# A change to a kernel

A Trainium2 kernel in Tile. Each change is traced through the code before it is run; then its result is given, and at the end why.

## The inputs

From the reference program:

~~~python
D_MODEL = 2048
BATCH = 1
SEQ = 256
DEPTH = 1
DEC_BATCH = 1
DEC_SEQ = 32
PAST_LEN = 512
CHUNK = 64
D_POOL = 1024
POOL_WINDOWS = (2, 4, 8, 16)
N_POOL_GROUPS = 4
POOL_GROUP = D_POOL // N_POOL_GROUPS
POOL_HIST = max(POOL_WINDOWS) - 1
D_SSD = 2048
SSD_HEAD_DIM = 64
SSD_HEADS = D_SSD // SSD_HEAD_DIM
SSD_GROUPS = 2
HEADS_PER_GROUP = SSD_HEADS // SSD_GROUPS
D_STATE = 128
SSD_CONV = 4
CONV_DIM = D_SSD + 2 * SSD_GROUPS * D_STATE
D_MIX = D_POOL + D_SSD
D_IN_PROJ = D_POOL + D_SSD + CONV_DIM + SSD_HEADS
D_FF = 5632
FFN_CONV = 3
EPS = 1e-6
kernel_name = "pool_ssd_hybrid_streaming_step"
_drawn_inputs = setup_inputs
def setup_inputs(seed: int = 0) -> dict:
    key = jax.random.key(seed)
    ks = jax.random.split(key, 32)
    f32 = jnp.float32
    nrm = lambda k, shape, sc: jax.random.normal(k, shape, f32) * sc
    gain = lambda k, shape: 1.0 + 0.1 * jax.random.normal(k, shape, f32)
    dt0 = jnp.exp(jax.random.uniform(ks[10], (DEPTH, SSD_HEADS), f32, np.log(1e-3), np.log(1e-1)))
    return {
        "x_prompt": nrm(ks[0], (BATCH, SEQ, D_MODEL), 1.0),
        "x_sample": nrm(ks[1], (DEC_BATCH, DEC_SEQ, D_MODEL), 1.0),
        "cache_pool": nrm(ks[2], (DEPTH, DEC_BATCH, POOL_HIST, D_POOL), 1.0),
        "state_ssd_conv": nrm(ks[3], (DEPTH, DEC_BATCH, SSD_CONV - 1, CONV_DIM), 1.0),
        "state_ssd": nrm(ks[4], (DEPTH, DEC_BATCH, SSD_HEADS, SSD_HEAD_DIM, D_STATE), 0.1),
        "state_ffn_conv": nrm(ks[5], (DEPTH, DEC_BATCH, FFN_CONV - 1, 2 * D_FF), 1.0),
        "norm_mix_pre": gain(ks[6], (DEPTH, D_MODEL)),
        "w_in": nrm(ks[7], (DEPTH, D_MODEL, D_IN_PROJ), D_MODEL ** -0.5),
        "w_pool": nrm(ks[8], (DEPTH, N_POOL_GROUPS, POOL_GROUP, POOL_GROUP), POOL_GROUP ** -0.5),
        "pool_scale": gain(ks[9], (DEPTH, D_POOL)),
        "ssd_conv_w": nrm(ks[11], (DEPTH, SSD_CONV, CONV_DIM), SSD_CONV ** -0.5),
        "ssd_conv_b": nrm(ks[12], (DEPTH, CONV_DIM), 0.02),
        "ssd_dt_bias": dt0 + jnp.log(-jnp.expm1(-dt0)),
        "ssd_a_log": jnp.log(jax.random.uniform(ks[13], (DEPTH, SSD_HEADS), f32, 1.0, 16.0)),
        "ssd_d": gain(ks[14], (DEPTH, SSD_HEADS)),
        "ssd_norm": gain(ks[15], (DEPTH, D_SSD)),
        "w_out": nrm(ks[16], (DEPTH, D_MIX, D_MODEL), D_MIX ** -0.5),
        "norm_mix_post": gain(ks[17], (DEPTH, D_MODEL)),
        "norm_ffn_pre": gain(ks[18], (DEPTH, D_MODEL)),
        "w_up": nrm(ks[19], (DEPTH, D_MODEL, 2 * D_FF), D_MODEL ** -0.5),
        "ffn_conv_w": nrm(ks[20], (DEPTH, FFN_CONV, 2 * D_FF), FFN_CONV ** -0.5),
        "ffn_conv_b": nrm(ks[21], (DEPTH, 2 * D_FF), 0.02),
        "w_down": nrm(ks[22], (DEPTH, D_FF, D_MODEL), D_FF ** -0.5),
        "norm_ffn_post": gain(ks[23], (DEPTH, D_MODEL)),
    }
def setup_inputs(seed=0):
    import zlib
    import numpy as np
    out = dict(_drawn_inputs(seed))
    spreads = {}
    factors = {'ffn_conv_b': 3.462}
    for name, (base, spread) in spreads.items():
        noise = np.random.default_rng([zlib.crc32(name.encode()), seed]).standard_normal(out[name].shape)
        drawn = base * np.exp(spread * noise) if base else spread * noise
        out[name] = __import__('jax').numpy.asarray(drawn.astype(out[name].dtype))
    for name, factor in factors.items():
        out[name] = (out[name] * factor).astype(out[name].dtype)
    return out
~~~

## The kernel

This version passes the check below. Parts that the changes do not touch are left out, as marked.

~~~python
from contextlib import ExitStack
import concourse.bass as bass
import concourse.tile as tile
from concourse import mybir
from concourse._compat import with_exitstack
from concourse.masks import make_identity
F32 = mybir.dt.float32
F32R = mybir.dt.float32r
AF = mybir.ActivationFunctionType
ALU = mybir.AluOpType
AX = mybir.AxisListType
PSUM = bass.MemoryType.PSUM
DRAM = bass.MemoryType.DRAM
P = 128
TC = {"schedule_with_timeline_sim": True}
D_MODEL = 2048
NP_ = 256
NS = 32
NT = NP_ + NS
D_POOL = 1024
D_SSD = 2048
CONV = 2560
HEADS = 32
D_FF = 5632
EPS = 1e-6
KD = D_MODEL // P
NX = D_SSD // P
NF = D_FF // P
NXC = CONV // P
NU = D_POOL // P
BLK = ((0, P), (P, P), (NP_, NS))
WINDOWS = (2, 4, 8, 16)
HALF = NF // 2
MW = 416
EVAC = 100
XS_RATE = (0, 0, 1, 0, 1, 0, 1, 0)
Z_RATE = (1, 0, 1, 1, 0, 1, 1, 0)
TAIL = NT - P
# ... lines 39 to 76 left out
):
    nc = tc.nc
    act, dve, pool, pe, sp = nc.scalar, nc.vector, nc.gpsimd, nc.tensor, nc.sync
    def rows(ap):
        return ap.rearrange("o (t p) -> (o t) p", p=P)
    def rows3(ap):
        return ap.rearrange("o r (t p) -> (o r t) p", p=P)
    def rows4(ap):
        return ap.rearrange("o b r (t p) -> (o b r t) p", p=P)
    const = ctx.enter_context(tc.tile_pool(name="const", bufs=1))
    wpool = ctx.enter_context(tc.tile_pool(name="wpool", bufs=4))
    apool = ctx.enter_context(tc.tile_pool(name="apool", bufs=16))
    bpool = ctx.enter_context(tc.tile_pool(name="bpool", bufs=20))
    acc_ps = ctx.enter_context(tc.tile_pool(name="acc_ps", bufs=5, space=PSUM))
    aux_ps = ctx.enter_context(tc.tile_pool(name="aux_ps", bufs=3, space=PSUM))
    dram = ctx.enter_context(tc.tile_pool(name="dram", bufs=1, space=DRAM))
    def aux(shape, name):
        return aux_ps.tile(shape, F32, tag="aux", name=name)
    def atile(name):
        return apool.tile([P, 2, NT], F32R, tag="a", name=name)
    def btile(name):
        return bpool.tile([P, NT], F32, tag="b", name=name)
    def split_from(a, src, scale=None):
        if scale is None:
            act.activation(a[:, 0, :], src, AF.Copy)
            dve.tensor_tensor(a[:, 1, :], src, a[:, 0, :].bitcast(F32), op=ALU.subtract)
        else:
            return (
                act.activation(a[:, 0, :], src, AF.Copy, scale=scale),
                dve.scalar_tensor_tensor(
                    a[:, 1, :], src, scale, a[:, 0, :].bitcast(F32), op0=ALU.mult, op1=ALU.subtract
                ),
            )
    ahead = [0]
    def fetch_w(view, kb, nk, c0, nc_):
        raw = wpool.tile([P, nk, nc_], F32, tag="raw", name="raw")
        with tc.high_priority(offset=ahead[0]):
            sp.dma_start(out=raw, in_=view[:, kb : kb + nk, c0 : c0 + nc_])
        return raw
    def split_w(raw, kb, nk, nc_, after=()):
        out = []
        step = min(nk, 1024 // nc_)
        for k in range(0, nk, step):
            n = min(step, nk - k)
            hi = wpool.tile([P, n, nc_], F32R, tag="hi", name="whi")
            lo = wpool.tile([P, n, nc_], F32R, tag="lo", name="wlo")
# ... lines 123 to 130 left out
    def split_narrow(raw, kb, nk, nc_, after):
        both = xin.tile([P, nk, 2, nc_], F32R, tag="both", bufs=2, name="both")
        with ExitStack() as order:
            order.enter_context(tc.high_priority(offset=ahead[0]))
            for ins in after:
                order.enter_context(tc.issue_after(ins.ins))
            act.activation(both[:, :, 0, :], raw, AF.Copy)
            dve.tensor_tensor(both[:, :, 1, :], raw, both[:, :, 0, :].bitcast(F32), op=ALU.subtract)
        return [(kb + k, both[:, k, :, :].rearrange("p r c -> p (r c)")) for k in range(nk)]
    def mm3(out, wh, wl, a, start, stop):
        pe.matmul(out, wh, a[:, 0, :], start=start, stop=False)
        pe.matmul(out, wh, a[:, 1, :], start=False, stop=False)
        pe.matmul(out, wl, a[:, 0, :], start=False, stop=stop)
    def project(view, groups, acts, ksplit, before=None, done=None, spare=(), hold=(), behind=None):
        n_all = sum(-(-w // P) for _, w in groups)
        accs = [acc_ps.tile([P, NT], F32, tag="acc", name="acc") for m in range(n_all - len(spare))]
        accs.extend(spare)
        k_first, k_last = ksplit[0][0], ksplit[-1][0] + ksplit[-1][1] - 1
        after = before(*ksplit[0]) if before else None
        for i, (kb, n) in enumerate(ksplit):
            raws = [fetch_w(view, kb, n, c0, w) for c0, w in groups]
            nxt = None
            if before and i + 1 < len(ksplit):
                nxt = before(*ksplit[i + 1])
            m0 = 0
            for raw, (c0, w) in zip(raws, groups):
                if w < P:
                    for k, both in split_narrow(raw, kb, n, w, after or ()):
                        o = accs[m0][: 2 * w, :]
                        pe.matmul(o, both, acts[k][:, 0, :], start=k == k_first, stop=False)
                        pe.matmul(o, both, acts[k][:, 1, :], start=False, stop=k == k_last)
                    continue
                parts = split_w(raw, kb, n, w, ((after or ()) if m0 else ()) + (hold if i else ()))
                for q, part in enumerate(parts):
                    for m in range(w // P):
                        c = slice(m * P, (m + 1) * P)
                        with ExitStack() as order:
                            if behind and part[-1][0] == k_last and m0 + m + 1 == n_all:
                                order.enter_context(tc.issue_after(behind[-1].ins))
                            for k, hi, lo in part:
                                mm3(accs[m0 + m], hi[:, c], lo[:, c], acts[k], k == k_first, k == k_last)
                        if done and i + 1 == len(ksplit) and q + 1 == len(parts):
                            done(m0 + m, accs[m0 + m])
                m0 += w // P
            after = nxt
        return accs
    def blocks_out(d, t, src, pool_):
        s = pool_.tile([P, NT], F32, tag="blocks", bufs=1, name="blocks")
        dve.transpose(s, src)
        dv = d[:, t * P : (t + 1) * P].rearrange("(j r) (i f) -> i r j f", r=32, f=32)
        for i in range(4):
            sp.dma_start(out=dv[i], in_=s[32 * i : 32 * (i + 1), :].rearrange("r (j f) -> r j f", f=32))
    K16 = [(0, 8), (8, 8)]
    ident = const.tile([P, P], F32, name="ident")
    make_identity(nc, ident)
    ones = const.tile([P, P], F32, name="ones")
    pool.memset(ones, 1.0)
    tri = const.tile([P, P], F32, name="tri")
# ... lines 189 to 191 left out
    eps_t = const.tile([P, 1], F32, name="eps_t")
    pool.memset(eps_t, EPS)
    warm = const.tile([P, 1], F32, name="warm")
    tc.keep_in_program_order(act.activation(warm, eps_t, AF.Copy))
    rec = const.tile([P, 16], F32, name="rec")
    for t in range(16):
        pool.memset(rec[:, t : t + 1], 1.0 / (t + 1))
    scan_one = const.tile([HEADS, NT], F32, name="scan_one")
# ... lines 200 to 202 left out
    sel = const.tile([HEADS, 2], F32, name="sel")
    pick = const.tile([HEADS, NX], F32, name="pick")
# ... lines 205 to 207 left out
    sel64 = const.tile([HEADS, 2, 64], F32, name="sel64")
    dve.tensor_copy(sel64, sel.unsqueeze(2).broadcast_to([HEADS, 2, 64]))
    NE = 4
    ebuf = []
    for i in range(NE):
        e = const.tile([P, 326], F32, name=f"ebuf{i}")
# ... lines 214 to 216 left out
    xin = start.enter_context(tc.tile_pool(name="xin", bufs=1))
    g0_in = xin.tile([KD, P], F32, name="g0_in")
    act.dma_start(out=g0_in, in_=rows(norm_mix_pre))
    pb_in = xin.tile([108, P], F32, name="pb_in")
# ... lines 221 to 224 left out
    xt = xin.tile([P, 2, D_MODEL], F32, name="xt")
    xs_ = xin.tile([NS, D_MODEL], F32, name="xs_")
    xpv = x_prompt.rearrange("o (b p) d -> p (o b) d", p=P)
    pa_in = xin.tile([124, P], F32, name="pa_in")
# ... lines 229 to 232 left out
    pc_in = xin.tile([120, P], F32, name="pc_in")
    pool.dma_start(out=pc_in, in_=rows4(cache_pool))
    hp = const.tile([HEADS, 3], F32, name="hp")
    for i, v in enumerate((ssd_dt_bias, ssd_a_log, ssd_d)):
        pool.dma_start(out=hp[:, i : i + 1], in_=v.rearrange("o h -> h o"))
    pf_in = xin.tile([NF * 2, 6, P], F32, name="pf_in")
# ... lines 239 to 243 left out
    def columns(src, n, name):
        o = const.tile([P, n], F32, name=name)
        p_ = aux([P, n], "pt")
        pe.transpose(p_, src, ident[:n, :n])
        dve.tensor_copy(o, p_)
        return o
    g_mix_pre = columns(g0_in, KD, "g0")
    xn = []
    xT = xin.tile([P, KD, NT], F32, name="xT")
    xT_d = dram.tile([P, KD, NT], F32, name="xT_d")
# ... lines 254 to 269 left out
    def parameters():
# ... lines 271 to 273 left out
        g_ffn_post = pb[:, 92:108]
        pa = columns(pa_in, 124, "pa")
        pah = const.tile([P, 100], F32, name="pah")
        act.activation(pah, pa[:, 0:100], AF.Copy, scale=0.5)
        p_scale = pa[:, 100:108]
        g_ssd = const.tile([P, NX], F32, name="g_ssd")
        act.activation(g_ssd, pa[:, 108:124], AF.Copy, scale=0.5)
        pc = columns(pc_in, 120, "pc")
        pf = const.tile([P, 6, NF * 2], F32, name="pf")
# ... lines 283 to 289 left out
    def first_in(kb, n):
        if kb == 12:
            prm.extend(parameters())
        return input_tiles(kb, n)
    win = w_in.rearrange("o (k p) c -> p (o k) c", p=P)
    O_Z, O_X = D_POOL, D_POOL + D_SSD
    O_B, O_C, O_DT = O_X + D_SSD, O_X + D_SSD + 256, O_X + CONV
# ... lines 297 to 300 left out
    ssum = xin.tile([P, 3], F32, name="ssum")
    pool.memset(ssum, 1.0)
    junk = xin.tile([P, D_MODEL], F32, name="junk")
# ... lines 304 to 306 left out
    rs = xin.tile([P, 3], F32, name="rs")
    act.activation(rs, ssum, AF.Sqrt, bias=eps_t, scale=1.0 / D_MODEL)
    dve.reciprocal(rs, rs)
    p_ = aux([P, NT], "prs")
# ... lines 311 to 314 left out
    rstd = const.tile([P, NT], F32, tag="spread", bufs=3, name="rstd")
    dve.tensor_copy(rstd, p_)
    pb, pah, g_mix_post, g_ffn_pre, g_ffn_post, pa, p_scale, g_ssd, pc, pf = prm
    start.close()
    mixer = ExitStack()
    mp = mixer.enter_context(tc.tile_pool(name="mixer", bufs=1))
    sc_stage = const.tile([P, 2, 3, NXC], F32, name="sc_stage")
    np_stage = const.tile([P, 2, 15, NU], F32, name="np_stage")
# ... lines 323 to 327 left out
    def conv_in(i, p_):
        e = ebuf[n_conv[0] % NE]
        n_conv[0] += 1
        with tc.high_priority(offset=EVAC):
            dve.tensor_tensor(e[:, 3:259], p_[:, :NP_], rstd[:, :NP_], op=ALU.mult)
            dve.tensor_tensor(e[:, 262:294], p_[:, NP_:], rstd[:, NP_:], op=ALU.mult)
        pool.tensor_copy(e[:, 259:262], hist_c[:, :, i])
        return e
    def conv_out(i, e, out):
# ... lines 337 to 339 left out
        c = mp.tile([P, 291], F32, tag="conv", bufs=2, name="conv")
# ... lines 341 to 345 left out
        th = mp.tile([P, 291], F32, tag="tanh", bufs=2, name="tanh")
# ... lines 347 to 349 left out
    v = mp.tile([HEADS, NT], F32, tag="z", bufs=4, name="v")
    dve.tensor_tensor(v, first[4][:HEADS, :], rstd[:HEADS, :], op=ALU.mult)
    v_lo = mp.tile([HEADS, NT], F32, tag="sq", bufs=2, name="v_lo")
# ... lines 353 to 357 left out
    def htile(name, n=NT, tag=None):
        return mp.tile([HEADS, n], F32, tag=tag or name, name=name, bufs={"z": 4}.get(tag, 2) if tag else 1)
# ... lines 360 to 362 left out
    act.activation(e_, e_, AF.Exp, scale=-1.0)
# ... lines 364 to 383 left out
    g = mp.tile([HEADS, 4, MW], F32, tag="m", bufs=2, name="g")[:, 0, :]
# ... lines 385 to 393 left out
    g_d = dram.tile([HEADS, MW], F32, name="g_d")
# ... lines 395 to 399 left out
    tok = mp.tile([P, 3, 2, HEADS], F32, name="tok")
    tokd = const.tile([P, 3, HEADS], F32, name="tokd")
    for b, (o, go) in enumerate(((0, 0), (P, 256), (TAIL, MW - P))):
        p_ = aux([P, 3, HEADS], "ptok")
# ... lines 404 to 413 left out
    p_ = aux([P, 2 * NX], "phv")
    pe.matmul(p_, sel64.rearrange("h r q -> h (r q)"), hv, start=True, stop=True)
    dcol = const.tile([P, 2 * NX], F32, name="dcol")
# ... lines 417 to 422 left out
    b_d = dram.tile([NT, 2 * P], F32, name="b_d")
    cbt = mp.tile([P, 2, MW], F32, name="cbt")
# ... lines 425 to 427 left out
        p_ = aux([P, MW], "pcb")
# ... lines 429 to 439 left out
    xs = []
    ready = []
    def ssd_first(q):
        gb = mp.tile([P, 4, MW], F32, tag="gb", bufs=2, name="gb")
        sp.dma_start(out=gb, in_=g_d[4 * q : 4 * q + 4, :].unsqueeze(0).broadcast_to([P, 4, MW]))
        h0 = mp.tile([P, 2 * P], F32, tag="h0", bufs=2, name="h0")
# ... lines 446 to 450 left out
        h0t = mp.tile([P, 2, P], F32, tag="h0t", bufs=2, name="h0t")
        dve.transpose(h0t.rearrange("p i c -> p (i c)"), h0)
        ce = mp.tile([P, 4, NS], F32, tag="ce", bufs=2, name="ce")
# ... lines 454 to 457 left out
    def ssd_quad(q):
# ... lines 459 to 462 left out
        xk = mp.tile([P, 3, 2 * P], F32, tag="xk", bufs=1, name="xk")
# ... lines 464 to 466 left out
        xw = mp.tile([P, 3, 2 * P], F32, tag="xw", bufs=2, name="xw")
# ... lines 468 to 471 left out
        m = mp.tile([P, 4, MW], F32, tag="m", bufs=2, name="m")
# ... lines 473 to 478 left out
        act.activation(m, m, AF.Exp, scale=-1.0)
# ... lines 480 to 501 left out
        for i in range(2):
            t = 2 * q + i
            dve.scalar_tensor_tensor(xs[t], xs[t], dcol[:, t : t + 1], ys[i], op0=ALU.mult, op1=ALU.add)
    def token_sums(p_, sq, first_, last_, pin=False):
        for b, o in enumerate((0, P, NT - P)):
            ins = pe.matmul(
                p_[:, b : b + 1], sq[:, o : o + P], ones[:, 0:1],
                start=first_ and b == 0, stop=last_ and b == 2, skip_group_check=True,
            )
            if pin:
                tc.keep_in_program_order(ins)
    def token_rstd(p_, scale, name):
        o = const.tile([P, 3], F32, tag="trs", bufs=2, name=name)
        act.activation(o, p_[:, 0:3], AF.Sqrt, bias=eps_t, scale=scale)
        dve.reciprocal(o, o)
        return o
    spread_last = []
    def spread(rs, name, pin=False, out=None):
        p_ = aux([P, NT], name) if out is None else out
        for b, (o, n) in enumerate(BLK):
            ins = pe.matmul(
                p_[:, o : o + n], rs[:, b : b + 1].broadcast_to([P, P]), ident[:, P - n :], start=True, stop=True
            )
            spread_last[:] = [ins]
            if pin:
                tc.keep_in_program_order(ins)
        return p_
    def rstd_all(sq, scale, name):
        p_ = aux([P, 4], "psum_t")
        token_sums(p_, sq, True, True)
        return spread(token_rstd(p_, scale, name), name)
    def copy_out(p_, pool_, name):
        o = pool_.tile([P, NT], F32, tag="spread", bufs=3, name=name)
        act.activation(o, p_, AF.Copy)
        return o
    def sq_add(accum, src, pool_, first_):
        if first_:
            act.activation(accum, src, AF.Square)
        else:
            q = pool_.tile([P, NT], F32, tag="sq", bufs=2, name="sq")
            act.activation(q, src, AF.Square)
            pool.tensor_tensor(accum, accum, q, op=ALU.add)
    gsum = [mp.tile([P, NT], F32, tag="gsum", bufs=2, name="gsum") for _ in range(2)]
    zs = {}
    def gate_in(t, p_):
        z = mp.tile([P, NT], F32, tag="z", bufs=4, name="z")
        with tc.high_priority(offset=EVAC):
            dve.tensor_tensor(z, p_, rstd, op=ALU.mult)
        zs[t] = z
    def gate_silu(t):
        th = mp.tile([P, NT], F32, tag="tanh", bufs=2, name="tanh_z")
        act.activation(th, zs[t], AF.Tanh, scale=0.5)
        dve.scalar_tensor_tensor(zs[t], th, 1.0, zs[t], op0=ALU.add, op1=ALU.mult)
    def gate_mul(t):
        dve.tensor_tensor(xs[t], xs[t], zs[t], op=ALU.mult)
        sq_add(gsum[t // 8], xs[t], mp, t % 8 == 0)
    def xs_evac(i, ps):
        for j in range(2):
            xs_in[2 * i + j] = conv_in(2 * i + j, ps[j])
    def xs_conv(i):
        for j in range(2):
            o = btile("xs")
            conv_out(2 * i + j, xs_in[2 * i + j], o)
            blocks_out(xs_d, 2 * i + j, o, mp)
            xs.append(o)
    xs_d = dram.tile([NT, D_SSD], F32, name="xs_d")
# ... lines 568 to 571 left out
    rg = []
    def run_quads(n):
        for _ in range(n):
            if quads and 2 * quads[0] + 1 < len(xs):
                done[0] = 2 * quads[0] + 1
                ssd_quad(quads.pop(0))
    def run_gates():
        while gates and gates[0] in zs and gates[0] <= done[0]:
            gate_mul(gates.pop(0))
# ... lines 581 to 585 left out
    for i in range(NX // 2):
# ... lines 587 to 595 left out
        if i == 4:
            assert gates[0] >= 8
            rg.append(copy_out(rstd_all(gsum[0], 0.25 / 1024, "rg0"), const, "rg0_"))
        if i > 4:
            for t in range(3 * i - 15, min(8, 3 * i - 12)):
                dve.tensor_tensor(xs[t], xs[t], rg[0], op=ALU.mult)
    run_quads(NX)
    run_gates()
    assert not gates and not quads
    def state_out(stage, n, outs, pool_):
        for s in range(2):
            p_ = aux([n, P], "pso")
            pe.transpose(p_, stage[:, s, :], ident)
            o = pool_.tile([P, P], F32, tag="so", bufs=2, name="so")
            act.activation(o[:n, :], p_, AF.Copy)
            sp.dma_start(out=outs[s], in_=o[:n, :])
    ups = [project(win, [(768, 256)], xn, K16)]
    rg.append(copy_out(rstd_all(gsum[1], 0.25 / 1024, "rg1"), const, "rg1_"))
    mixer.close()
    outp = ExitStack()
    op_ = outp.enter_context(tc.tile_pool(name="outp", bufs=1))
    ubuf = []
    for i in range(4):
        e = op_.tile([P, 350], F32, name=f"ubuf{i}")
# ... lines 620 to 625 left out
    def pool_in(i, p_):
        u = u_of[i] = ubuf[n_u[0] % 4]
        n_u[0] += 1
        with tc.high_priority(offset=EVAC):
            dve.tensor_tensor(u[:, 15:271], p_[:, :NP_], rstd[:, :NP_], op=ALU.mult)
            dve.tensor_tensor(u[:, 286:318], p_[:, NP_:], rstd[:, NP_:], op=ALU.mult)
        pool.tensor_copy(u[:, 271:286], hist_u[:, :, i])
    def pool_tile(i):
        u = u_of[i]
        w = WINDOWS[i // 2]
        pool.tensor_copy(
            np_stage[:, :, :, i], u[:, 256:350].rearrange("p (s c) -> p s c", c=47)[:, :, 0:15]
        )
        cur, k = u, 1
        while k < w:
            s = op_.tile([P, 318], F32, tag="win", bufs=3, name="win")
            dve.tensor_tensor(s[:, 2 * k - 1 :], cur[:, 2 * k - 1 : 318], cur[:, k - 1 : 318 - k], op=ALU.add)
            cur, k = s, 2 * k
        dve.scalar_tensor_tensor(
            cur[:, 15 : 14 + w], cur[:, 15 : 14 + w], float(w), rec[:, : w - 1], op0=ALU.mult, op1=ALU.mult
        )
        d = op_.tile([P, NT], F32, tag="dpool", bufs=2, name="dpool")
        dve.scalar_tensor_tensor(d[:, :NP_], cur[:, 15:271], 1.0 / w, u[:, 15:271], op0=ALU.mult, op1=ALU.subtract)
        dve.scalar_tensor_tensor(d[:, NP_:], cur[:, 286:318], 1.0 / w, u[:, 286:318], op0=ALU.mult, op1=ALU.subtract)
        a = op_.tile([P, 2, NT], F32R, tag="du", bufs=4, name="du")
        split_from(a, d)
        uin[i] = a
    wpv = w_pool.rearrange("o g (k p) c -> p (o g k) c", p=P)
    def pool_group(i):
        raw = fetch_w(wpv, 2 * i, 2, 0, 256)
        wq = split_w(raw, 0, 2, 256)[0]
        for j in range(2):
            o = acc_ps.tile([P, NT], F32, tag="acc", name="acc")
            c = slice(j * P, (j + 1) * P)
            for k, hi, lo in wq:
                mm3(o, hi[:, c], lo[:, c], uin[2 * i + k], k == 0, k == 1)
            a = op_.tile([P, 2, NT], F32R, name=f"mixp{2 * i + j}")
            split_from(a, o, p_scale[:, 2 * i + j : 2 * i + j + 1])
            mix[2 * i + j] = a
    for n, i in enumerate((3, 2, 1, 0)):
        ps = ups.pop() if n == 0 else project(win, [(256 * i, 256)], xn, K16)
        for j in range(2):
            pool_in(2 * i + j, ps[j])
        for t in range(8 + 2 * n, 10 + 2 * n):
            dve.tensor_tensor(xs[t], xs[t], rg[1], op=ALU.mult)
# ... lines 671 to 674 left out
    for t in range(NX):
        a = atile("mixs")
        split_from(a, xs[t], g_ssd[:, t : t + 1])
        mix[NU + t] = a
        if t == 3:
# ... lines 680 to 682 left out
    xT = op_.tile([P, KD, NT], F32, name="xT2")
    x1 = []
    msum = op_.tile([P, NT], F32, name="msum")
# ... lines 686 to 688 left out
    def mix_out(p_):
# ... lines 690 to 693 left out
        else:
            q = op_.tile([P, NT], F32, name=f"msq{m}")
            with tc.high_priority(offset=400):
                act.activation(q, p_, AF.Square)
            last_sq.append(q)
        if m == KD - 1:
            for i, q in enumerate(last_sq):
                token_sums(p_m, q, False, i == 1, pin=True)
        act.activation(o, p_, AF.Copy, scale=g_mix_post[:, m : m + 1])
        x1.append(o)
    btok = op_.tile([P, 2, 3, P], F32, name="btok")
    for gi in range(2):
# ... lines 706 to 709 left out
    def state_in(t, spare=False):
        if spare:
            xw, a = btile("xw_p"), btile("xw_s")
            xp, xq, h = xw[:, : 2 * P], a[:, :P], a[:, P : 2 * P]
        else:
            a = op_.tile([P, 2, NT], F32R, tag="du", bufs=4, name="xw")
            a = a.rearrange("p r c -> p (r c)").bitcast(F32)
            xp, xq, h = a[:, : 2 * P], a[:, 2 * P : 3 * P], a[:, 3 * P : 4 * P]
        c = slice(t * P, (t + 1) * P)
        w = tokd[:, :, 2 * t : 2 * t + 2]
        pool.dma_start(out=xp.rearrange("p (b c) -> p b c", b=2), in_=xs_d[:NP_, c].rearrange("(b p) c -> p b c", p=P))
        pool.dma_start(out=xq, in_=xs_d[TAIL:, c])
        pool.dma_start(out=h, in_=h0v[:, t, :])
        for x_, w_, n in ((xp, w[:, 0:2, :], 2), (xq, w[:, 2:3, :], 1)) if spare else ((a[:, : 3 * P], w, 3),):
            o = x_.rearrange("p (b r q) -> p b r q", b=n, r=2)
            dve.tensor_tensor(o, o, w_.unsqueeze(3).broadcast_to([P, n, 2, 64]), op=ALU.mult)
        dve.tensor_scalar(h, h, dcol[:, NX + t : NX + t + 1], None, op0=ALU.mult)
        return xp, xq, h
    def state_mm(t, xp, xq, h, pin=False):
        gi = t // 8
        st = acc_ps.tile([P, 2, P], F32, tag="acc", name="pst")
        for o, x_, b in ((0, xp[:, :P], 0), (0, xp[:, P:], 1), (1, xq, 2)):
            ins = pe.matmul(st[:, o, :], x_, btok[:, gi, b, :], start=b != 1, stop=b != 0)
            if pin:
                tc.keep_in_program_order(ins)
        ho = op_.tile([P, 318], F32, tag="win", bufs=3, name="ho")[:, : 2 * P].rearrange("p (r c) -> p r c", r=2)
        act.activation(ho, st, AF.Copy)
        pool.tensor_tensor(ho[:, 1, :], ho[:, 1, :], h, op=ALU.add)
        sp.dma_start(out=hpv[:, t, :], in_=ho[:, 0, :])
        sp.dma_start(out=hsv[:, t, :], in_=ho[:, 1, :])
    LATE = NX - 6
    late_in = []
    def mix_before(g):
        def hook(kb, n):
            if g == 0 and kb == 0:
                pool_group(0)
            if g == 7 and kb == 0:
                token_sums(p_m, msum, True, False)
        return hook
    for grp in ((0, 1), (2,), (3,), (4,), (5,), (6,), (7,)):
# ... lines 750 to 753 left out
        if grp[0] < 6:
            for t in range(LATE * (grp[0] - 2) // 4, LATE * (grp[0] - 1) // 4) if grp[0] else ():
                state_mm(t, *state_in(t))
        elif grp[0] == 6:
            late_in = [state_in(t, t >= LATE + 4) for t in range(LATE, NX)]
        if grp[0] == 0:
            sp.dma_start(out=xT, in_=xT_d)
            state_out(sc_stage.rearrange("p s r t -> p s (r t)"), 60, (rows4(new_sconv_p), rows4(new_sconv_s)), op_)
            state_out(np_stage.rearrange("p s r t -> p s (r t)"), 120, (rows4(new_pool_p), rows4(new_pool_s)), op_)
    rm_t = token_rstd(p_m, 1.0 / D_MODEL, "rm")
    for t in range(LATE, LATE + 2):
        state_mm(t, *late_in[t - LATE], pin=True)
    rm_p = spread(rm_t, "rm", pin=True)
    for t in range(LATE + 2, NX):
        state_mm(t, *late_in[t - LATE], pin=True)
    up_acc = [aux([P, NT], "acc_x") for _ in range(2)]
    hn = []
    late = []
    xsum = op_.tile([P, NT], F32, name="xsum")
    squares = {}
    for s in range(KD + 2):
# ... lines 775 to 779 left out
        if 0 <= s - 1 < KD:
# ... lines 781 to 790 left out
            q = xsum if t == 0 else op_.tile([P, NT], F32, tag="sq", bufs=2, name="sq")
            act.activation(q, x1[t], AF.Square)
            squares[t] = q
            hn.append(a)
        if 0 < s - 2:
            tc.keep_in_program_order(dve.tensor_tensor(xsum, xsum, squares.pop(s - 2), op=ALU.add))
    norm_2 = []
    def ffn_rstd():
        if not norm_2:
            p_r = aux([P, NT + 4], "psum_r")
            token_sums(p_r[:, NT:], xsum, True, True)
            with tc.high_priority(offset=800):
                rs = token_rstd(p_r[:, NT:], 1.0 / D_MODEL, "r2")
                norm_2.append(copy_out(spread(rs, "r2", out=p_r[:, :NT]), const, "r2_"))
        return norm_2[0]
    x1d = dram.tile([NT, D_MODEL], F32, name="x1d")
    outp.close()
    ffn = ExitStack()
    fp = ffn.enter_context(tc.tile_pool(name="ffn", bufs=1))
    wuv = w_up.rearrange("o (k p) c -> p (o k) c", p=P)
    wdv = w_down.rearrange("o (k p) c -> p (o k) c", p=P)
    fc_stage = fp.tile([P, 2, 2, 2 * NF], F32, name="fc_stage")
    nconv = [0]
    def fconv(i, p_):
        e = ebuf[nconv[0] % NE]
        nconv[0] += 1
        pool.tensor_copy(e[:, 258:260], pf[:, 4:6, i])
        r2 = ffn_rstd()
        with tc.high_priority(offset=EVAC):
            dve.tensor_tensor(e[:, 2:258], p_[:, :NP_], r2[:, :NP_], op=ALU.mult)
            dve.tensor_tensor(e[:, 260:292], p_[:, NP_:], r2[:, NP_:], op=ALU.mult)
        pool.tensor_copy(
            fc_stage[:, :, :, i], e[:, 256:324].rearrange("p (s c) -> p s c", c=34)[:, :, 0:2]
        )
        c = fp.tile([P, 290], F32, tag="fc", bufs=6, name="fc")
        act.activation(c, e[:, 0:290], AF.Identity, bias=pf[:, 3, i : i + 1], scale=pf[:, 0, i : i + 1])
        for r_ in range(1, 3):
            dve.scalar_tensor_tensor(c, e[:, r_ : r_ + 290], pf[:, r_, i : i + 1], c, op0=ALU.mult, op1=ALU.add)
        return c
    f = []
    def finish_pair(cg, cv):
        act.activation(cg, cg, AF.Silu)
        fr = fp.tile([P, NT], F32, tag="fr", bufs=2, name="fr")
        dve.tensor_tensor(fr[:, :NP_], cg[:, :NP_], cv[:, :NP_], op=ALU.mult)
        dve.tensor_tensor(fr[:, NP_:], cg[:, 258:], cv[:, 258:], op=ALU.mult)
        a = fp.tile([P, 2, NT], F32R, tag="fa", bufs=23, name="fa")
        split_from(a, fr)
        f.append(a)
    conv_ = {}
    def up(tiles, spare=()):
        each = [(kind, j0 + i) for kind, j0, n in tiles for i in range(n)]
        def out(m, p_):
            kind, j = each[m]
            conv_[kind, j] = fconv(kind * NF + j, p_)
        project(
            wuv, [(kind * D_FF + j * P, n * P) for kind, j, n in tiles], hn,
            [(0, 4), (4, 4), (8, 4), (12, 4)] if spare else K16, done=out, spare=spare,
            hold=tuple(late) if spare else (), behind=spread_last if spare else None,
        )
    def up_half(lo_, hi_):
        for j in range(lo_, hi_, 2):
            if j == 0:
                up(((0, 0, 2), (1, 0, 2), (0, 2, 2), (1, 2, 1)), up_acc)
            else:
                if j != 2:
                    up(((0, j, 2),))
                up(((1, j, 2),) if j != 2 else ((1, 3, 1),))
                for t in range(j - 2, j) if j <= KD else ():
                    blocks_out(x1d, t, x1[t], fp)
            for q in range(j, j + 2):
                finish_pair(conv_.pop((0, q)), conv_.pop((1, q)))
    part = []
    up_half(0, HALF)
    for m in range(0, KD, 2):
        for p_ in project(wdv[:, 0:HALF, :], [(m * P, 256)], f[:HALF], [(0, 8), (8, 8), (16, 6)]):
            o = btile("part")
# ... lines 867 to 869 left out
    for s, o_ in enumerate((new_fconv_p, new_fconv_s)):
        p_ = aux([2 * NF, 2, P], "pfo")
        for r_ in range(2):
            pe.transpose(p_[:, r_, :], fc_stage[:, s, r_, :], ident)
        so = fp.tile([2 * NF, 2, P], F32, tag="fso", bufs=1, name="fso")
        act.activation(so, p_, AF.Copy)
        sp.dma_start(out=o_.rearrange("o b r (t p) -> t (o b r) p", p=P), in_=so)
    f2 = f[HALF:]
    fsum = fp.tile([P, NT], F32, tag="fc", bufs=6, name="fsum")
    tc.keep_in_program_order(act.activation(warm, eps_t, AF.Sqrt))
    xr = []
    for q in range(4):
        for b in range(2):
            t = apool.tile([P, 512], F32, tag="a", name="xr")
            sp.dma_start(out=t, in_=x1d[b * P : (b + 1) * P, 512 * q : 512 * (q + 1)])
            xr.append(t)
    xr_s = apool.tile([P, 512], F32, tag="a", name="xr_s")
    for q in range(4):
        sp.dma_start(out=xr_s[NS * q : NS * (q + 1), :], in_=x1d[NP_:NT, 512 * q : 512 * (q + 1)])
    ft = [apool.tile([P, 512], F32, tag="a", name="ft") for _ in range(6)]
    ft += [bpool.tile([P, NT], F32, tag="b", name="ft3") for _ in range(2)]
    ft_s = apool.tile([P, 512], F32, tag="a", name="ft_s")
    p_f0 = aux([P, 4], "psum_f0")
    p_f1 = aux([P, 4], "psum_f1")
    fd = dram.tile([NT, D_MODEL], F32, name="fd")
    pin = tc.keep_in_program_order
    def to_tokens(t):
        blocks_out(fd, t, part[t], fp)
        q, n = t // 4, (t % 4 + 1) * P
        if t % 4 == 3 or t == KD - 3:
            c = slice(512 * q, 512 * q + n)
            for b in range(2):
                sp.dma_start(out=ft[2 * q + b][:, :n], in_=fd[b * P : (b + 1) * P, c])
            sp.dma_start(out=ft_s[NS * q : NS * (q + 1), :n], in_=fd[NP_:NT, c])
    def first_sums(sq, first_):
        pin(pe.matmul(p_f0[:, 0:1], sq[:, :P], ones[:, 0:1], start=first_, stop=not first_, skip_group_check=True))
    def other_sums(sq, first_):
        pin(pe.matmul(p_f1[:, 0:1], sq[:, P:NP_], ones[:, 0:1], start=first_, stop=False, skip_group_check=True))
        for q in range(4):
            pin(pe.matmul(
                p_f1[NS * q : NS * q + NS, 1:2], sq[:, NP_:], ones[:, 0:1],
                start=False, stop=not first_ and q == 3, skip_group_check=True,
            ))
    def factors(p_, n, name):
        o = const.tile([P, 3], F32, tag="trs", bufs=2, name=name)[:, :n]
        pin(act.activation(o, p_[:, 0:n], AF.Sqrt, bias=eps_t, scale=1.0 / D_MODEL))
        pin(dve.reciprocal(o, o))
        return o
    def down_out(t, p_):
        dve.tensor_tensor(part[t], part[t], p_, op=ALU.add)
        sq_add(fsum, part[t], fp, t == 0)
        act.activation(part[t], part[t], AF.Copy, scale=g_ffn_post[:, t : t + 1])
    n_tok = [0]
    for m in range(0, KD - 2, 2):
        def hook(kb, n):
            if m and kb == 16:
                while n_tok[0] < m:
                    to_tokens(n_tok[0])
                    n_tok[0] += 1
# ... lines 929 to 932 left out
    A, B = KD - 2, KD - 1
    K22 = [(0, 8), (8, 8), (16, 6)]
    raws = [fetch_w(wdv[:, HALF:, :], kb, n, A * P, 256) for kb, n in K22]
    def one_tile(t):
        out = []
        for (kb, n), raw in zip(K22, raws):
            out += split_w(raw[:, :, (t - A) * P : (t - A + 1) * P], kb, n, P)[0]
        return out
    p_a = acc_ps.tile([P, NT], F32, tag="acc", name="acc")
    for k, hi, lo in one_tile(A):
# ... lines 943 to 947 left out
    last = [acc_ps.tile([P, 4 * P], F32, tag="acc", name="pft") for b in range(2)] + [aux([P, 2 * P], "pft")]
    p_b = [acc_ps.tile([P, 2, n], F32, tag="acc", name="acc") for n in (NT - P, P)]
    def tile_out(t, c, p_, sq):
        with tc.high_priority(offset=400):
            dve.tensor_tensor(part[t][:, c], part[t][:, c], p_, op=ALU.add)
            act.activation(sq[:, c], part[t][:, c], AF.Square)
            act.activation(part[t][:, c], part[t][:, c], AF.Copy, scale=g_ffn_post[:, t : t + 1])
    def turn(t, b):
        c = slice((t - A) * P, (t - A + 1) * P)
        if b == 2:
            pin(pe.matmul(last[2][P - NS :, c], part[t][:, NP_:], ident, start=True, stop=True))
        else:
            pin(pe.transpose(last[b][:, 2 * P + c.start : 2 * P + c.stop], part[t][:, b * P : (b + 1) * P], ident))
    def last_mm(o, k, hi, lo, c):
        end = k == HALF - 1
        for w, r in ((hi, slice(0, 2)), (lo, 0)) if not end else ((hi, 0), (hi, 1), (lo, 0)):
            pin(pe.matmul(
                o if r == slice(0, 2) else o[:, 0, :], w, f2[k][:, r, c],
                start=k == 0 and w is hi, stop=end and w is lo, skip_group_check=True,
            ))
    def add_to(t, c, p_):
        return pin(dve.tensor_tensor(part[t][:, c], part[t][:, c], p_, op=ALU.add))
    sq = {t: fp.tile([P, NT], F32, tag="fr", bufs=2, name="fsq") for t in (A, B)}
    tile_out(A, slice(0, NT), p_a, sq[A])
    dve.tensor_tensor(fsum, fsum, sq[A], op=ALU.add)
    C1, C0 = slice(P, NT), slice(0, P)
    for k, hi, lo in wb:
        last_mm(p_b[0], k, hi, lo, C1)
        if k == 8:
            first_sums(fsum, True)
            other_sums(fsum, True)
            for b in range(3):
                turn(A, b)
            for b in range(2):
                act.activation(last[b][:, : 2 * P], ft[6 + b][:, : 2 * P], AF.Copy)
    add_to(B, C1, p_b[0][:, 1, :])
    tile_out(B, C1, p_b[0][:, 0, :], sq[B])
    for k, hi, lo in wb:
        last_mm(p_b[1], k, hi, lo, C0)
        if k == 3:
            other_sums(sq[B], False)
            rf = factors(p_f1, 2, "rf1")
        if k == 6:
            turn(B, 1)
            turn(B, 2)
            act.activation(ft_s[P - NS :, 2 * P :], last[2][P - NS :, :], AF.Copy)
    def y_out(q, b, rf):
        x = xr[2 * q + b]
        pin(dve.scalar_tensor_tensor(x, ft[2 * q + b] if q < 3 else last[b], rf, x, op0=ALU.mult, op1=ALU.add))
        pin(sp.dma_start(out=y_prompt[0][b * P : (b + 1) * P, 512 * q : 512 * (q + 1)], in_=x))
    for q in range(3):
        y_out(q, 1, rf[:, 0:1])
    pin(dve.scalar_tensor_tensor(xr_s, ft_s, rf[:, 1:2], xr_s, op0=ALU.mult, op1=ALU.add))
    pin(sp.dma_start(out=y_sample[0].rearrange("s (q c) -> q s c", q=4), in_=xr_s))
    add_to(B, C0, p_b[1][:, 1, :])
    add_to(B, C0, p_b[1][:, 0, :])
    pin(act.activation(sq[B][:, C0], part[B][:, C0], AF.Square))
    pin(act.activation(part[B][:, C0], part[B][:, C0], AF.Copy, scale=g_ffn_post[:, B : B + 1]))
    y_out(3, 1, rf[:, 0:1])
    first_sums(sq[B], False)
    p_y = acc_ps.tile([P, 512], F32, tag="acc", name="py_")
    pin(pe.matmul(p_y, ident, xr[0], start=True, stop=False))
    turn(B, 0)
    rf = factors(p_f0, 1, "rf0")
    diag = fp.tile([P, P], F32, tag="fc", bufs=6, name="diag")
    pin(dve.tensor_scalar(diag, ident, rf[:, 0:1], None, op0=ALU.mult))
    pin(pe.matmul(p_y, diag, ft[0], start=False, stop=True))
    pin(act.activation(xr[0], p_y, AF.Copy))
    y_out(1, 0, rf[:, 0:1])
    y_out(2, 0, rf[:, 0:1])
    pin(sp.dma_start(out=y_prompt[0][0:P, 0:512], in_=xr[0]))
    y_out(3, 0, rf[:, 0:1])
    ffn.close()
_INS = [
# ... lines 1022 to 1026 left out
_OUTS = [
# ... lines 1028 to 1030 left out
def kernel(**inputs):
# ... lines 1032 to 1036 left out
    for name in _INS:
        a = _np.ascontiguousarray(inputs[name])
        arrays[f"in_{name}"] = a
        args.append(nc.dram_tensor(f"in_{name}", a.shape, mybir.dt.from_np(a.dtype), kind="ExternalInput").ap())
    for i, shape in enumerate(_OUTS):
        args.append(nc.dram_tensor(f"out_{i}", shape, F32, kind="ExternalOutput").ap())
# ... lines 1043 to 1047 left out
~~~

## The check

Each version is built for the chip and then run in the instruction-level simulator with its race detector on. The run must end, and the outputs must be finite and agree with the reference within bounds. A version can fail by a data race, a semaphore race, a deadlock, NaN or inf, wrong values, a read of memory that it has not written, or a refusal by the build. The simulator fills memory that was never written with NaN and refuses most reads of bytes that still belong to an earlier tile. Tile gives a tile its slot at its first write; tiles of one tag take their slots in the order in which the code first writes them, while other ready work may be reordered; a deadlock over slots is found when the kernel is built.

## Change 1, to the kernel above

~~~diff
--- before.py
+++ after.py
@@ -33,6 +33,7 @@
 HALF = NF // 2
 MW = 416
 EVAC = 100
+SUMS_AFTER = 2
 XS_RATE = (0, 0, 1, 0, 1, 0, 1, 0)
 Z_RATE = (1, 0, 1, 1, 0, 1, 1, 0)
 TAIL = NT - P
@@ -165,7 +166,7 @@
                     for m in range(w // P):
                         c = slice(m * P, (m + 1) * P)
                         with ExitStack() as order:
-                            if behind and part[-1][0] == k_last and m0 + m + 1 == n_all:
+                            if behind and part[-1][0] == k_last and m0 + m > SUMS_AFTER:
                                 order.enter_context(tc.issue_after(behind[-1].ins))
                             for k, hi, lo in part:
                                 mm3(accs[m0 + m], hi[:, c], lo[:, c], acts[k], k == k_first, k == k_last)
@@ -515,21 +516,27 @@
         act.activation(o, p_[:, 0:3], AF.Sqrt, bias=eps_t, scale=scale)
         dve.reciprocal(o, o)
         return o
-    spread_last = []
+    sums_at = []
     def spread(rs, name, pin=False, out=None):
         p_ = aux([P, NT], name) if out is None else out
         for b, (o, n) in enumerate(BLK):
             ins = pe.matmul(
                 p_[:, o : o + n], rs[:, b : b + 1].broadcast_to([P, P]), ident[:, P - n :], start=True, stop=True
             )
-            spread_last[:] = [ins]
             if pin:
                 tc.keep_in_program_order(ins)
         return p_
-    def rstd_all(sq, scale, name):
-        p_ = aux([P, 4], "psum_t")
-        token_sums(p_, sq, True, True)
-        return spread(token_rstd(p_, scale, name), name)
+    def rstd_all(sq, scale, name, pin=False):
+        p_ = aux([P, NT], "psum_t")
+        ins = pe.matmul(p_, ones, sq, start=True, stop=True)
+        if pin:
+            tc.keep_in_program_order(ins)
+            sums_at.append(ins)
+        with tc.high_priority(offset=800 if pin else 0):
+            o = const.tile([P, NT], F32, tag="spread", bufs=3, name=name)
+            act.activation(o, p_, AF.Sqrt, bias=eps_t, scale=scale)
+            dve.reciprocal(o, o)
+        return o
     def copy_out(p_, pool_, name):
         o = pool_.tile([P, NT], F32, tag="spread", bufs=3, name=name)
         act.activation(o, p_, AF.Copy)
@@ -595,7 +602,7 @@
         run_gates()
         if i == 4:
             assert gates[0] >= 8
-            rg.append(copy_out(rstd_all(gsum[0], 0.25 / 1024, "rg0"), const, "rg0_"))
+            rg.append(rstd_all(gsum[0], 0.25 / 1024, "rg0"))
         if i > 4:
             for t in range(3 * i - 15, min(8, 3 * i - 12)):
                 dve.tensor_tensor(xs[t], xs[t], rg[0], op=ALU.mult)
@@ -610,7 +617,7 @@
             act.activation(o[:n, :], p_, AF.Copy)
             sp.dma_start(out=outs[s], in_=o[:n, :])
     ups = [project(win, [(768, 256)], xn, K16)]
-    rg.append(copy_out(rstd_all(gsum[1], 0.25 / 1024, "rg1"), const, "rg1_"))
+    rg.append(rstd_all(gsum[1], 0.25 / 1024, "rg1"))
     mixer.close()
     outp = ExitStack()
     op_ = outp.enter_context(tc.tile_pool(name="outp", bufs=1))
@@ -666,12 +673,12 @@
         ps = ups.pop() if n == 0 else project(win, [(256 * i, 256)], xn, K16)
         for j in range(2):
             pool_in(2 * i + j, ps[j])
-        for t in range(8 + 2 * n, 10 + 2 * n):
-            dve.tensor_tensor(xs[t], xs[t], rg[1], op=ALU.mult)
         if n:
             pool_tile(2 * i + 2)
             pool_tile(2 * i + 3)
             pool_group(i + 1)
+            for t in range(5 + 3 * n, min(8 + 3 * n, NX)):
+                tc.keep_in_program_order(dve.tensor_tensor(xs[t], xs[t], rg[1], op=ALU.mult))
     for t in range(NX):
         a = atile("mixs")
         split_from(a, xs[t], g_ssd[:, t : t + 1])
@@ -698,6 +705,8 @@
             last_sq.append(q)
         if m == KD - 1:
             for i, q in enumerate(last_sq):
+                if i:
+                    state_mm(LATE, *late_in[0], pin=True)
                 token_sums(p_m, q, False, i == 1, pin=True)
         act.activation(o, p_, AF.Copy, scale=g_mix_post[:, m : m + 1])
         x1.append(o)
@@ -755,13 +764,13 @@
             for t in range(LATE * (grp[0] - 2) // 4, LATE * (grp[0] - 1) // 4) if grp[0] else ():
                 state_mm(t, *state_in(t))
         elif grp[0] == 6:
-            late_in = [state_in(t, t >= LATE + 4) for t in range(LATE, NX)]
+            late_in[:] = [state_in(t, t >= LATE + 4) for t in range(LATE, NX)]
         if grp[0] == 0:
             sp.dma_start(out=xT, in_=xT_d)
             state_out(sc_stage.rearrange("p s r t -> p s (r t)"), 60, (rows4(new_sconv_p), rows4(new_sconv_s)), op_)
             state_out(np_stage.rearrange("p s r t -> p s (r t)"), 120, (rows4(new_pool_p), rows4(new_pool_s)), op_)
     rm_t = token_rstd(p_m, 1.0 / D_MODEL, "rm")
-    for t in range(LATE, LATE + 2):
+    for t in range(LATE + 1, LATE + 2):
         state_mm(t, *late_in[t - LATE], pin=True)
     rm_p = spread(rm_t, "rm", pin=True)
     for t in range(LATE + 2, NX):
@@ -795,14 +804,6 @@
         if 0 < s - 2:
             tc.keep_in_program_order(dve.tensor_tensor(xsum, xsum, squares.pop(s - 2), op=ALU.add))
     norm_2 = []
-    def ffn_rstd():
-        if not norm_2:
-            p_r = aux([P, NT + 4], "psum_r")
-            token_sums(p_r[:, NT:], xsum, True, True)
-            with tc.high_priority(offset=800):
-                rs = token_rstd(p_r[:, NT:], 1.0 / D_MODEL, "r2")
-                norm_2.append(copy_out(spread(rs, "r2", out=p_r[:, :NT]), const, "r2_"))
-        return norm_2[0]
     x1d = dram.tile([NT, D_MODEL], F32, name="x1d")
     outp.close()
     ffn = ExitStack()
@@ -815,7 +816,7 @@
         e = ebuf[nconv[0] % NE]
         nconv[0] += 1
         pool.tensor_copy(e[:, 258:260], pf[:, 4:6, i])
-        r2 = ffn_rstd()
+        r2 = norm_2[0]
         with tc.high_priority(offset=EVAC):
             dve.tensor_tensor(e[:, 2:258], p_[:, :NP_], r2[:, :NP_], op=ALU.mult)
             dve.tensor_tensor(e[:, 260:292], p_[:, NP_:], r2[:, NP_:], op=ALU.mult)
@@ -839,13 +840,18 @@
     conv_ = {}
     def up(tiles, spare=()):
         each = [(kind, j0 + i) for kind, j0, n in tiles for i in range(n)]
+        waiting = []
         def out(m, p_):
-            kind, j = each[m]
-            conv_[kind, j] = fconv(kind * NF + j, p_)
+            waiting.append((each[m], p_))
+            if not norm_2 and m == SUMS_AFTER:
+                norm_2.append(rstd_all(xsum, 1.0 / D_MODEL, "r2", pin=True))
+            while norm_2 and waiting:
+                (kind, j), p_ = waiting.pop(0)
+                conv_[kind, j] = fconv(kind * NF + j, p_)
         project(
             wuv, [(kind * D_FF + j * P, n * P) for kind, j, n in tiles], hn,
             [(0, 4), (4, 4), (8, 4), (12, 4)] if spare else K16, done=out, spare=spare,
-            hold=tuple(late) if spare else (), behind=spread_last if spare else None,
+            hold=tuple(late) if spare else (), behind=sums_at if spare else None,
         )
     def up_half(lo_, hi_):
         for j in range(lo_, hi_, 2):
@@ -947,6 +953,7 @@
     wb = one_tile(B)
     last = [acc_ps.tile([P, 4 * P], F32, tag="acc", name="pft") for b in range(2)] + [aux([P, 2 * P], "pft")]
     p_b = [acc_ps.tile([P, 2, n], F32, tag="acc", name="acc") for n in (NT - P, P)]
+    p_c = [aux([P, NT - P], "acc_c"), aux([P, P], "acc_c")]
     def tile_out(t, c, p_, sq):
         with tc.high_priority(offset=400):
             dve.tensor_tensor(part[t][:, c], part[t][:, c], p_, op=ALU.add)
@@ -958,13 +965,14 @@
             pin(pe.matmul(last[2][P - NS :, c], part[t][:, NP_:], ident, start=True, stop=True))
         else:
             pin(pe.transpose(last[b][:, 2 * P + c.start : 2 * P + c.stop], part[t][:, b * P : (b + 1) * P], ident))
-    def last_mm(o, k, hi, lo, c):
-        end = k == HALF - 1
-        for w, r in ((hi, slice(0, 2)), (lo, 0)) if not end else ((hi, 0), (hi, 1), (lo, 0)):
-            pin(pe.matmul(
-                o if r == slice(0, 2) else o[:, 0, :], w, f2[k][:, r, c],
-                start=k == 0 and w is hi, stop=end and w is lo, skip_group_check=True,
-            ))
+    def last_mm(r, k, hi, lo, c):
+        if k == HALF - 1:
+            for i, (w, x) in enumerate(((hi, 0), (hi, 1), (lo, 0))):
+                pin(pe.matmul(p_c[r], w, f2[k][:, x, c], start=not i, stop=i == 2))
+            return
+        o, end = p_b[r], k == HALF - 2
+        pin(pe.matmul(o, hi, f2[k][:, :, c], start=k == 0, stop=end, skip_group_check=True))
+        pin(pe.matmul(o[:, 0, :], lo, f2[k][:, 0, c], start=False, stop=end, skip_group_check=True))
     def add_to(t, c, p_):
         return pin(dve.tensor_tensor(part[t][:, c], part[t][:, c], p_, op=ALU.add))
     sq = {t: fp.tile([P, NT], F32, tag="fr", bufs=2, name="fsq") for t in (A, B)}
@@ -972,7 +980,7 @@
     dve.tensor_tensor(fsum, fsum, sq[A], op=ALU.add)
     C1, C0 = slice(P, NT), slice(0, P)
     for k, hi, lo in wb:
-        last_mm(p_b[0], k, hi, lo, C1)
+        last_mm(0, k, hi, lo, C1)
         if k == 8:
             first_sums(fsum, True)
             other_sums(fsum, True)
@@ -980,14 +988,15 @@
                 turn(A, b)
             for b in range(2):
                 act.activation(last[b][:, : 2 * P], ft[6 + b][:, : 2 * P], AF.Copy)
-    add_to(B, C1, p_b[0][:, 1, :])
-    tile_out(B, C1, p_b[0][:, 0, :], sq[B])
+    for x in range(2):
+        add_to(B, C1, p_b[0][:, x, :])
+    tile_out(B, C1, p_c[0], sq[B])
     for k, hi, lo in wb:
-        last_mm(p_b[1], k, hi, lo, C0)
-        if k == 3:
+        last_mm(1, k, hi, lo, C0)
+        if k == 5:
             other_sums(sq[B], False)
             rf = factors(p_f1, 2, "rf1")
-        if k == 6:
+        if k == 8:
             turn(B, 1)
             turn(B, 2)
             act.activation(ft_s[P - NS :, 2 * P :], last[2][P - NS :, :], AF.Copy)
@@ -999,18 +1008,19 @@
         y_out(q, 1, rf[:, 0:1])
     pin(dve.scalar_tensor_tensor(xr_s, ft_s, rf[:, 1:2], xr_s, op0=ALU.mult, op1=ALU.add))
     pin(sp.dma_start(out=y_sample[0].rearrange("s (q c) -> q s c", q=4), in_=xr_s))
-    add_to(B, C0, p_b[1][:, 1, :])
-    add_to(B, C0, p_b[1][:, 0, :])
+    for x in range(2):
+        add_to(B, C0, p_b[1][:, x, :])
+    add_to(B, C0, p_c[1])
     pin(act.activation(sq[B][:, C0], part[B][:, C0], AF.Square))
-    pin(act.activation(part[B][:, C0], part[B][:, C0], AF.Copy, scale=g_ffn_post[:, B : B + 1]))
     y_out(3, 1, rf[:, 0:1])
     first_sums(sq[B], False)
     p_y = acc_ps.tile([P, 512], F32, tag="acc", name="py_")
     pin(pe.matmul(p_y, ident, xr[0], start=True, stop=False))
+    rf = factors(p_f0, 1, "rf0")
+    pin(act.activation(part[B][:, C0], part[B][:, C0], AF.Copy, scale=g_ffn_post[:, B : B + 1]))
     turn(B, 0)
-    rf = factors(p_f0, 1, "rf0")
     diag = fp.tile([P, P], F32, tag="fc", bufs=6, name="diag")
-    pin(dve.tensor_scalar(diag, ident, rf[:, 0:1], None, op0=ALU.mult))
+    pin(act.activation(diag, ident, AF.Copy, scale=rf[:, 0:1]))
     pin(pe.matmul(p_y, diag, ft[0], start=False, stop=True))
     pin(act.activation(xr[0], p_y, AF.Copy))
     y_out(1, 0, rf[:, 0:1])
~~~

### Trace

1. The diff, hunk by hunk.
 - `SUMS_AFTER = 2` is added. In `project`, the `issue_after` condition changes from `m0 + m + 1 == n_all` to `m0 + m > SUMS_AFTER`.
 - `spread_last` becomes `sums_at`. `rstd_all` becomes one matmul of `ones` with `sq` into an aux bank `[P, NT]`, then Sqrt and reciprocal into a `const` tile of tag "spread".
 - The `rg` calls lose `copy_out`.
 - The `rg[1]` multiplies move under `if n:` with new ranges, and are pinned.
 - `mix_out` gains a pinned `state_mm(LATE, ...)`. `late_in[:] =` replaces rebinding. The later loop starts at LATE + 1.
 - `ffn_rstd` goes; `fconv` reads `norm_2[0]`; `up` queues outputs in `waiting`.
 - `p_c` adds two tiles of tag "aux". `last_mm` writes the final k into `p_c`.
 - The adds at the tail gain `p_c`; `other_sums` moves to k 5 and the turns to k 8.
 - `factors`, the Copy of `part[B]` and `turn(B, 0)` are reordered; `diag` is made on ScalarE.

2. `rstd_all` first. Is the sum the same quantity? `pe.matmul(p_, ones, sq, ...)` gives `ones.T @ sq`, so every partition row holds the column sums over 128 partitions, already spread over NT = 288 tokens. That is 288 × 4 = 1152 bytes, inside one 2 KiB bank. The Sqrt uses `bias=eps_t` and the same scale, then the reciprocal. `gsum[0]`, `gsum[1]` and `xsum` are F32 as `ones` is. The value agrees with the old two-stage path.

3. Does the "spread" tag, with `bufs=3`, suffer? Its tiles in order are `rstd`, `rg0`, `rg1`, `rm_`, `r2`, the same five as `rstd`, `rg0_`, `rg1_`, `rm_`, `r2_`. The fourth and the fifth each need a free slot of the tag; the last printed readers of `rstd`, the `pool_in` multiplies, and those of `rg0` and `rg1`, the multiplies of `xs[t]`, come before both. None of them depends on `r2`.

4. The `rg[1]` ranges: n = 1 gives `range(8, 11)`, n = 2 gives `range(11, 14)`, n = 3 gives `range(14, min(17, 16))`. Tiles 8 to 15 are each multiplied once, before the `mixs` split. Coverage is complete.

5. `late_in`: the list is filled in place when `grp[0] == 6`, and `mix_out` for m = 15 runs in group 7. Whatever the order of the omitted lines 750-753, group 7 comes in a later iteration than the fill. `state_mm(LATE, *late_in[0])` therefore finds tiles, and the later loop covers LATE + 1 and then LATE + 2 onwards, so no state tile is done twice. Its `pst` is an "acc" bank, while `p_m` is a separate live tile, so the open accumulation in `p_m` keeps its written bits.

6. `up` with `spare`: widths 256, 256, 256, 128 give m = 0 to 6. Seven outputs are five acc banks plus two `up_acc` aux banks. On the last K piece `done(2)` calls `rstd_all(..., pin=True)`, which appends to `sums_at`, before m = 3 is issued. So `behind[-1]` exists when `m0 + m > 2` first holds, at m = 3. Aux then holds `up_acc` twice and `psum_t`: three of three slots. `psum_t` is read by the Sqrt, which waits only on the sum. Then `waiting` drains 0, 1, 2 and each later output at once. Nothing is left in `waiting`, and later calls find `norm_2` filled. That part holds together.

7. The tail: what lives in the "aux" tag? `aux_ps` has `bufs=3`, and `aux()` always uses `tag="aux"`. With acc's five slots that fills the eight PSUM banks. Tiles at the tail: `p_f0`, `p_f1`, `last[2]` from `aux([P, 2 * P], "pft")`, and the new `p_c[0]` and `p_c[1]`. That is five tiles on three slots, so release order decides.

8. First writes, by hand. In the first loop at k = 0 to 7 only `p_b[0]` is written. At k = 8: `first_sums(fsum, True)` writes `p_f0` (slot 1), `other_sums(fsum, True)` writes `p_f1` (slot 2), and `turn(A, 2)` writes `last[2]` (slot 3). At k = 20, `end` is true for `p_b[0]`. At k = 21 = HALF - 1, `pe.matmul(p_c[0], w, ...)` is the first write of `p_c[0]`, needing a fourth slot. Earlier aux tiles such as "pfo" give up slots beforehand, but the three slots are by then taken by these three tiles.

9. Could one of the three be released before k = 21 completes?
 - `p_f1`: its last reader is `factors(p_f1, 2, "rf1")`, in the second loop at k = 5. It follows `other_sums(sq[B], False)`, which reads `sq[B][:, P:NP_]`. That is written by `tile_out(B, C1, p_c[0], sq[B])`, whose first line adds `p_c[0]`. So the release of `p_f1` needs `p_c[0]` to have been written.
 - `last[2]`: its last reader is the copy to `ft_s` at second-loop k = 8, after `turn(B, 2)` reads `part[B][:, NP_:]`. That slice receives `p_c[0]` and the gain in the same `tile_out`. It too needs `p_c[0]`.
 - `p_f0`: its last reader is `factors(p_f0, 1, "rf0")`, after `first_sums(sq[B], False)` on `sq[B][:, C0]`. That comes after `add_to(B, C0, p_c[1])`, and `p_c[1]` is written only at the second loop's k = 21, pinned on TensorE after the first loop. It needs `p_c[0]` as well.

10. Could the scheduler sidestep this by giving `p_c[0]` its slot earlier, ahead of `p_f0`? Tiles of one tag are first written in code order, and `p_c[0]` is fourth. The `pin` on every `last_mm`, sum and turn also keeps TensorE in this order. Even if order were free, one of the other three would then wait on a slot. Declaring `p_c` before the loop reserves nothing, since a slot comes at the first write. The cycle is closed: `p_c[0]` waits for a release, and each of the three releases waits for data through `p_c[0]`.

11. Remaining places, briefly. `last_mm` in k 0 to 20 starts on the `hi` matmul over both halves, so the `lo` matmul accumulates. `p_b[0]` is 2 × 160 fp32 = 1280 bytes, one bank. `diag` on ScalarE takes a `[P, 1]` scale from `rf`, a legal operand. The reordered Copy of `part[B][:, C0]` still precedes `turn(B, 0)`, and `sq[B]` is squared before the gain. The acc tag holds `last[0]`, `last[1]` and two `p_b`, with the fifth slot left by `p_a` for `p_y`. Deciding lines inside `split_w` and `mix_out` are partly left out and do not bear on the aux tag.

12. Weighing: the arithmetic hunks hold on the printed lines. The one fault is the aux tag at the tail: three slots held by `p_f0`, `p_f1` and `last[2]` while `p_c[0]` requests a fourth, on every schedule. The forecast is that the build finds a deadlock over slots before anything runs.

Verdict before the run: it deadlocks (chance of passing: 3 in 100).

### Result

The version deadlocked.

~~~text
DeadlockException: Deadlock detected!
Tile acc_c_15435 (needed by I-15496, InstMatmult from kernel.py::971) is waiting for a slot of tag 'aux' of pool 'aux_ps' (bufs=3); all of that tag's slots are held by pft_15432, psum_f0_14018, psum_f1_14019.
If the tiles on a line above must be live at the same time, raise bufs= for their tag or give some of them another tag.
  line 1053, in kernel: with tile.TileContext(nc, **TC) as tc:
~~~

## Trying a fix

Steps 8 to 10 found it: `acc_c_15435` is `p_c[0]`, and `pft_15432`, `psum_f0_14018` and `psum_f1_14019` are the holders named there, on `bufs=3`. The repair must give `p_c` slots whose release needs no `p_c` data; `acc_ps` recycles such slots.

~~~diff
--- before.py
+++ after.py
@@ -954,5 +954,5 @@
     last = [acc_ps.tile([P, 4 * P], F32, tag="acc", name="pft") for b in range(2)] + [aux([P, 2 * P], "pft")]
     p_b = [acc_ps.tile([P, 2, n], F32, tag="acc", name="acc") for n in (NT - P, P)]
-    p_c = [aux([P, NT - P], "acc_c"), aux([P, P], "acc_c")]
+    p_c = [acc_ps.tile([P, n], F32, tag="acc", name="acc_c") for n in (NT - P, P)]
     def tile_out(t, c, p_, sq):
         with tc.high_priority(offset=400):
~~~

First writes in tag "acc" run `p_a`, `p_b[0]`, `last[0]`, `last[1]`, `p_c[0]`, filling five slots. Then `p_b[1]`, `p_c[1]` and `p_y` can reuse those of `p_a`, `p_b[0]` and `p_c[0]`, each freed by an earlier add on VectorE. Aux returns to three tail tiles and PSUM stays at eight banks. The remaining risk is a second fault hidden by the stopped build, in the new sums or the reordered tail; both recount cleanly. Chance of passing: 87 in 100.

The patched version passed the check.

The run confirms that the build orders the tail and that its values agree; it was not run on a chip, and it tests no hunk alone. The patch cures the fault and keeps the change; tag "acc" now serves eight tail tiles from its five slots, where it served six before. "must give `p_c` slots whose release needs no `p_c` data" is too strict: a tile's slot may not wait for that tile's own data.

## Why change 1 failed

The rule that decides it is that a tile takes its slot at its first write and keeps it to its last use. A tile whose slot can be freed only through its own data is never written. The first half comes from the check's text, the cycle from the code.

The passing kernel had the three aux tiles but no `p_c`: the last k went into `p_b[0]` and `p_b[1]`, so each holder could finish.

On a chip. The build stops while the instructions are being ordered, so no program exists and nothing reaches a chip.

The trace in hindsight. Steps 7 to 9 decided it, and they hold: five tail tiles against three slots, then each holder traced back to `p_c[0]`. Recounted: 288 × 4 = 1152 bytes, 2 × 160 × 4 = 1280 bytes, ranges 8 to 15 each once, HALF - 1 = 21. In step 10 a wait on a slot would not by itself be a deadlock; the code order of first writes and step 9 carry the point. Step 5 leans on left-out lines for where `p_m` lives and for the place of `mix_out`. The failed build ran nothing in the simulator, so no value in steps 2 to 6 and 11 is tested by it; the patched version keeps those hunks and passed the simulator. The trace named no second fault, and none showed.

To carry over. When a change adds a tile to a tag, list the tiles that hold the tag's slots at its first write and trace each one's last use: if every slot is held and all of those last uses need the new tile's data, the build will deadlock.
